# A change to a kernel

A Trainium2 kernel in Tile. Each change is traced through the code before it is run; then its result is given, and at the end why.

## The inputs

From the reference program:

~~~python
D_MODEL = 1024
BATCH = 1
SEQ = 256
DEPTH = 2
A_HEADS = 4
A_DK = 128
A_DV = 128
CONV_K = 4
B_HEADS = 4
B_DK = 128
B_DV = 128
CHUNK = 64
C_HEADS = 16
C_KV_HEADS = 4
C_GROUP = C_HEADS // C_KV_HEADS
C_HD = 64
WINDOW = 128
ROPE_THETA = 10000.0
D_FF = 4 * D_MODEL
PLE_DIM = 256
EPS = 1e-6
N_EVEN = (DEPTH + 1) // 2
N_ODD = DEPTH // 2
A_QK = A_HEADS * A_DK
A_V = A_HEADS * A_DV
B_QK = B_HEADS * B_DK
B_V = B_HEADS * B_DV
A_CONV_CH = 2 * A_QK + A_V
A_COLS = 2 * A_QK + A_V + 2 * A_HEADS + A_V
B_COLS = 2 * B_QK + B_V + 2 * B_HEADS + B_V
IN_COLS = A_COLS + B_COLS
MIX_AB = A_V + B_V
C_Q = C_HEADS * C_HD
C_KV = C_KV_HEADS * C_HD
C_COLS = C_Q + 2 * C_KV
F32 = jnp.float32
MEM_LEN = 256
N_HEADS_GROUP = 4
HEAD_DIM = 64
GROUP_WIDTH = N_HEADS_GROUP * HEAD_DIM
N_GROUPS = 5
MIX_WIDTH = N_GROUPS * GROUP_WIDTH
MLA_Q_RANK = 192
MLA_KV_RANK = 128
MLA_NOPE_DIM = 64
MLA_ROPE_DIM = 32
MLA_QK_DIM = MLA_NOPE_DIM + MLA_ROPE_DIM
DIFF_QK_DIM = HEAD_DIM // 2
MOBA_TOPK = 3
def setup_inputs(seed=0):
    out = dict(first_inputs(seed))
    for name, value in second_inputs(seed + 1).items():
        if name != "x":
            out[name + "_2"] = value
    return out
def setup_inputs(seed=0):
    import zlib
    import numpy as np
    out = dict(_drawn_inputs(seed))
    spreads = {}
    factors = {'i_bias_b': 64.0,
     'attn_norm_2': 3.189,
     'mem_norm_2': 8.0,
     'mla_cq_norm_2': 8.0,
     'mla_ckv_norm_2': 8.0,
     'mla_q_norm_2': 8.0,
     'mla_k_norm_2': 8.0,
     'fox_q_norm_2': 8.0,
     'fox_k_norm_2': 8.0,
     'moba_q_norm_2': 8.0,
     'moba_k_norm_2': 8.0,
     'diff_lambda_2': 5.048,
     'diff_q_norm_2': 8.0,
     'diff_k_norm_2': 8.0,
     'diff_sub_norm_2': 6.961,
     'mem_q_norm_2': 8.0,
     'mem_k_norm_2': 8.0,
     'ffn_conv_b_2': 8.0}
    for name, (base, spread) in spreads.items():
        noise = np.random.default_rng([zlib.crc32(name.encode()), seed]).standard_normal(out[name].shape)
        drawn = base * np.exp(spread * noise) if base else spread * noise
        out[name] = jnp.asarray(drawn.astype(out[name].dtype))
    for name, factor in factors.items():
        out[name] = (out[name] * factor).astype(out[name].dtype)
    return out
~~~

## The kernel

This version passes the check below. Parts that the changes do not touch are left out, as marked.

~~~python
import math
from contextlib import ExitStack
import numpy as np
import concourse.bass as bass
import concourse.tile as tile
from concourse import mybir
from concourse._compat import with_exitstack
F32 = mybir.dt.float32
F32R = mybir.dt.float32r
BF16 = mybir.dt.bfloat16
I32 = mybir.dt.int32
AF = mybir.ActivationFunctionType
OP = mybir.AluOpType
AX = mybir.AxisListType.X
P = 128
D = 1024
EPS = 1e-6
# ... lines 18 to 26 left out
KEEP = {'w2': 9, 'ps': 2, 'sm': 8}
# ... lines 28 to 68 left out
def _constants():
    import ml_dtypes
    i = np.arange(P)
    row, col = i[:, None], i[None, :]
# ... lines 73 to 172 left out
    one = np.ones(64, f32)
# ... lines 174 to 218 left out
    __slots__ = ("eng", "call", "args", "kwargs", "cost", "lag", "preds", "succs", "tiles", "table", "rank", "alt")
# ... lines 220 to 224 left out
class Recorder:
# ... lines 226 to 231 left out
    def __init__(self, nc):
        self.engines = {"pe": nc.tensor, "act": nc.scalar, "dve": nc.vector, "pool": nc.gpsimd, "sp": nc.sync}
        self.ops, self.pools, self.tile_pool, self.seen = [], {}, {}, {}
    def engine(self, name):
        rec = self
# ... lines 237 to 240 left out
    def new(self, pool, bufs, tile):
        self.pools[pool] = bufs
        self.tile_pool[tile.name] = pool
        return tile
# ... lines 245 to 247 left out
        alt.eng, alt.call, alt.args, alt.kwargs = second
# ... lines 249 to 251 left out
    def copy(self, out, src, scale=1.0):
        first = "act", "activation", (out, src, AF.Copy), {"scale": scale}
# ... lines 254 to 257 left out
    def scalar(self, *args, **kwargs):
        self.either(("pool", "tensor_scalar", args, kwargs), ("dve", "tensor_scalar", args, kwargs))
    def box(self, x):
# ... lines 261 to 266 left out
        row = 1
        for s in ap.tensor.shape[1:]:
            row *= s
        p0, f0 = divmod(ap.offset, row)
        return ap.name, p0, p0 + steps[0][1], f0, f0 + sum((n - 1) * s for s, n in steps[1:]) + 1
    def note(self, eng, call, args, kwargs):
        op = Op()
        op.eng, op.call, op.args, op.kwargs = eng, call, args, kwargs
# ... lines 275 to 284 left out
        for x, write in [(x, False) for x in rest + ins] + [(x, True) for x in outs]:
            b = self.box(x)
            if b is not None:
                self.touch(i, op, b, write)
        self.ops.append(op)
    def touch(self, i, op, b, write):
# ... lines 291 to 293 left out
        if name not in op.tiles and name in self.tile_pool:
# ... lines 295 to 309 left out
    def price(self, op, out, ins):
        n = _size(ins[0] if op.call == "tensor_reduce" else out)
        scalars = {"tensor_scalar": op.args[2:4], "scalar_tensor_tensor": op.args[2:3]}.get(op.call, tuple(op.kwargs.values()))
        per_row = sum(hasattr(x, "tensor") or hasattr(x, "tag_meta") for x in scalars)
        psum = any(x.space == bass.MemoryType.PSUM for x in ins)
        if op.eng == "pe":
# ... lines 316 to 319 left out
        if op.eng == "act":
            return n / 1.2 + (51 if psum else 93) + 93 * per_row
        if op.eng == "dve":
            single = op.call in ("tensor_scalar", "tensor_copy") and not psum
# ... lines 324 to 329 stand in the diff
        ops = self.ops
        n = len(ops)
        wait = [len(op.succs) for op in ops]
        after = [0.0] * n
        free = {e: 0.0 for e in self.engines}
        avail = {e: [] for e in self.engines}
        for i, op in enumerate(ops):
            if not wait[i]:
                avail[op.eng].append(i)
        for _ in range(n):
            best = None
            for e, cand in avail.items():
                for i in cand:
                    key = (max(after[i], free[e]), -starts[i])
                    if best is None or key < best[0]:
# ... lines 345 to 347 left out
            avail[op.eng].remove(i)
            op.rank = free[op.eng] = best[0][0] + op.cost
            for j in op.preds:
                after[j] = max(after[j], op.rank + ops[j].lag[op.eng])
                wait[j] -= 1
                if not wait[j]:
                    avail[ops[j].eng].append(j)
    def order(self):
        ops = self.ops
# ... lines 357 to 360 left out
        for op in reversed(ops):
            op.rank = op.cost + max((ops[j].rank + op.lag[ops[j].eng] for j in op.succs), default=0.0)
        best = self.arrange()
        for _ in range(ROUNDS):
# ... lines 365 to 367 left out
        for i, op in enumerate(ops):
            if op.alt is not None and op.eng != choice[i]:
                self.swap(op)
        return seq
    def swap(self, op):
        for k in ("eng", "call", "args", "kwargs", "cost", "table"):
# ... lines 374 to 376 left out
        op.lag = self.LAG[op.eng]
    def arrange(self):
        ops = self.ops
        n = len(ops)
        first, last = {}, {}
        for i, op in enumerate(ops):
            for t in op.tiles:
                first.setdefault(t, i)
                last[t] = i
        left = {}
        for op in ops:
            for t in op.tiles:
                left[t] = left.get(t, 0) + 1
        use = {p: np.zeros(n + 1, np.int32) for p in self.pools}
        pool = self.tile_pool
        for t in first:
            use[pool[t]][first[t] : last[t] + 1] += 1
        for p, u in use.items():
            assert u.max() <= self.pools[p], (p, int(u.max()), self.pools[p])
        slots = {p: [dict.fromkeys(self.engines, 0.0) for _ in range(b)] for p, b in self.pools.items()}
# ... lines 397 to 400 left out
        table, taken, cold = 0, set(), 4200.0
        avail = {e: [] for e in self.engines}
        def offer(i):
            avail[ops[i].eng].append(i)
            if ops[i].alt is not None:
                avail[ops[i].alt.eng].append(i)
        for i, op in enumerate(ops):
# ... lines 408 to 413 stand in the diff
                top += 1
            lead = ops[by_rank[top]].rank
            best = None
            for e, cand in avail.items():
                pick = None
                for i in cand:
                    op = ops[i]
                    at = max(free[e], ready_at[i])
                    if op.alt is not None:
                        here, there = (op, op.alt) if e == op.eng else (op.alt, op)
                        if max(free[there.eng], ready_at[i]) + there.cost + FLEX[there.eng] < at + here.cost + FLEX[e]:
                            continue
                    if pick is not None and at > pick[0] and at > pick[3]:
                        continue
                    ok = True
                    for t in op.tiles:
# ... lines 430 to 436 stand in the diff
                        else:
                            at = max(at, given[t][e])
                    if not ok:
                        continue
                    key = (max(at, free[e]), -op.rank)
                    if pick is None or key < pick[1]:
                        pick = (at, key, i, free[e])
                if pick is not None and (best is None or pick[0] < best[0]):
                    best = (pick[0], pick[2], e)
            at, i, eng = best
            op = ops[i]
            avail[op.eng].remove(i)
            if op.alt is not None:
                avail[op.alt.eng].remove(i)
                if eng == op.alt.eng:
                    self.swap(op)
            cost = op.cost
            if op.table is not None and op.table != table:
                cost += 1300
                table = op.table
            if op.eng == "pe":
# ... lines 458 to 461 left out
            end = at + cost
            free[op.eng] = end
            gone[i] = True
# ... lines 465 to 470 stand in the diff
                    slots[p].remove(given[t])
                    busy[t] = dict.fromkeys(self.engines, 0.0)
                    use[p][p0 : first[t]] += 1
                for e, lag in op.lag.items():
                    busy[t][e] = max(busy[t][e], end + lag)
                left[t] -= 1
                if not left[t]:
                    slots[p].append(busy[t])
                    use[p][p0 : last[t] + 1] -= 1
            for j in op.succs:
                ready_at[j] = max(ready_at[j], end + op.lag[ops[j].eng])
# ... lines 482 to 484 left out
            while p0 < n and gone[p0]:
                p0 += 1
        self.starts = {i: at for at, i in out}
        return max(free.values()), self.starts, [i for _, i in out], [op.eng for op in ops]
    def issue(self):
        for i in self.order():
            op = self.ops[i]
            getattr(self.engines[op.eng], op.call)(*op.args, **op.kwargs)
class Loom:
    def __init__(self):
        self.chains, self.finished, self.busy = [], set(), False
    def spawn(self, chain, key=None):
        self.chains.append((chain, key))
        self.step()
    def step(self):
        if self.busy:
            return
        self.busy = moved = True
        while moved:
            moved = False
            for c in list(self.chains):
                if c not in self.chains:
                    continue
                while True:
# ... lines 509 to 511 left out
                    moved = True
# ... lines 513 to 527 left out
def program(ctx, tc, A, out, dbg=None):
    nc = tc.nc
    rec = Recorder(nc)
    act, dve, pe, sp, pool = (rec.engine(n) for n in ("act", "dve", "pe", "sp", "pool"))
    uid = [0]
    loom = Loom()
    cpool = ctx.enter_context(tc.tile_pool(name="cpool", bufs=1))
# ... lines 535 to 539 left out
    psp = ctx.enter_context(tc.tile_pool(name="psp", bufs=8, space=bass.MemoryType.PSUM))
# ... lines 541 to 543 left out
    def w2(a=None, dt=F32):
        t = rec.new("w2", NW2 - SLACK, w2p.tile([P, 512], dt, tag="w2", name=nm("w")))
        return t.rearrange("p (a b) -> p a b", a=a) if a else t[:, :]
    def small(w=32):
        t = rec.new("sm", NSM - SLACK, smp.tile([P, 32], F32, tag="sm", name=nm("s")))
        return t[:, :w]
    def acc():
        return rec.new("ps", 8, psp.tile([P, 512], F32, tag="ps", name=nm("ps")))[:, :]
# ... lines 552 to 556 left out
    def fold(ap, a):
        return ap.rearrange("p (a b) -> p a b", a=a)
    def flat(ap):
        return ap.rearrange("p a b -> p (a b)")
    def bc(ap, n):
        s = list(ap.shape)
        return ap.unsqueeze(len(s)).to_broadcast(s + [n])
    def bm(ap, n):
        s = list(ap.shape)
# ... lines 566 to 568 left out
    def halves(ap):
        return [ap[:, 0:512], ap[:, 512:1024]]
    def dump(name, ap):
        if dbg is not None and name in dbg:
            sp.dma_start(out=dbg[name], in_=ap)
    def dumph(n):
        for t in range(2):
            dump(f"{n}_{t}", h[t])
    cf = cpool.tile([P, NCF], F32, name="cf")
    cb = cpool.tile([P, NCB], BF16, name="cb")
    cols = cpool.tile([P, NCOLS], F32, name="cols")
    rows = cpool.tile([P, NROWS], F32, name="rows")
    pos = cpool.tile([P, 4], I32, name="pos")
    h = [cpool.tile([P, D], F32, name=f"h{t}") for t in range(2)]
    aTh = cpool.tile([P, 8, 256], F32R, name="aTh")
    aTl = cpool.tile([P, 8, 256], F32R, name="aTl")
    def gain(i):
        t = rec.new("gb", NGB, gbp.tile([P, D], F32, tag="gb", name=nm("gb")))
# ... lines 587 to 595 left out
        at, w = COLS[n]
        return cols[:, at + i : at + i + 1]
# ... lines 598 to 603 stand in the diff
        return ident[:, row : row + 1].to_broadcast([P, P])
    def block(name, i, k, w):
        n = k * w
        raw = rec.new("raw", NRAW, rawp.tile([P, 2048], F32, tag="raw", name=nm("raw")))
        sp.dma_start(out=raw[:, :n], in_=A[name][i])
        hi = rec.new("hi", NHL, hlp.tile([P, 2048], F32R, tag="hi", name=nm("hi")))
        lo = rec.new("lo", NHL, hlp.tile([P, 2048], F32R, tag="lo", name=nm("lo")))
# ... lines 611 to 614 left out
        return fold(hi[:, :n], k), fold(lo[:, :n], k)
    def whole(name, i, k, w):
        t = rec.new("hi", NHL, hlp.tile([P, 2048], F32R, tag="hi", name=nm("hi")))
        n = k * w
        sp.dma_start(out=f(t[:, :n]), in_=A[name][i])
        return fold(f(t[:, :n]), k)
# ... lines 621 to 623 left out
    def tmm(bank, hi, lo, n=2):
        for j in range(n):
            c = ts(j)
            o = bank[:, j, :]
# ... lines 628 to 633 left out
    def nmm(banks, a, hi, lo, first, last, n=512):
        for i, b in enumerate(banks):
            pe.matmul(b[:, :n], a[0], hi[:, i * n : (i + 1) * n], start=first, stop=False)
        for i, b in enumerate(banks):
            pe.matmul(b[:, :n], a[0], lo[:, i * n : (i + 1) * n], start=False, stop=False)
        for i, b in enumerate(banks):
# ... lines 640 to 645 left out
    def stream(name, items, acts, kpb, halves_, n, seq, done, before=None):
        first, last = {}, {}
        for t in range(2):
            for i, tt in seq:
                if tt == t:
                    first.setdefault((items[i][0], t), i)
                    last[items[i][0], t] = i
        banks, live = {}, {}
        w = halves_ * n
        for i, t in seq:
# ... lines 656 to 658 left out
            if before is not None:
                before(items[i], t)
            if (c, t) not in banks:
                banks[c, t] = [acc() for _ in range(halves_)]
            hi, lo = live[i]
            for j in range(kpb):
                nmm(banks[c, t], acts(t, k0 + j), hi[:, j, :], lo[:, j, :],
                    first[c, t] == i and j == 0, last[c, t] == i and j == kpb - 1, n)
                if (j + 1) * 3 * halves_ % 6 == 0:
                    loom.step()
            if last[c, t] == i:
                done(c, t, banks.pop((c, t)))
# ... lines 671 to 724 stand in the diff
            pe.transpose(b[: s.shape[-1], i, :], s, ident)
        return b
# ... lines 727 to 734 left out
    def four_T(src):
        b = transposes([src[:, ts(i)] for i in range(4)])
# ... lines 737 to 773 stand in the diff
    def rope(dst, x, tc_, ts_, nh, half):
        n = 2 * half
        a = fold(w2()[:, : nh * n], nh)
        b = fold(w2()[:, : nh * n], nh)
        dve.tensor_tensor(a, x, bm(tc_, nh), op=OP.mult)
        dve.tensor_tensor(b[:, :, :half], x[:, :, half:], bm(ts_[:, :half], nh), op=OP.mult)
        dve.tensor_tensor(b[:, :, half:], x[:, :, :half], bm(ts_[:, half:], nh), op=OP.mult)
        dve.tensor_tensor(dst, a, b, op=OP.add)
    def scores(t, qT, kT, heads, nk, mask, diag=True):
        b = wk(len(heads))
        n = len(heads)
        for i, hd in enumerate(heads):
            pe.matmul(b[:, i, :nk], qT(hd)[:, ts(t)], kT(hd)[:, :nk], start=(mask is None or i == 0), stop=(mask is None))
        if mask is not None and nk == 256 and diag:
            pe.matmul(b[:, :, P:256], identb, fold(mask, n)[:, :, P:256], start=False, stop=True)
        elif mask is not None:
            pe.matmul(flat(b)[:, : n * nk], identb, mask, start=False, stop=True)
        return b
    def softmax_bank(b, nh, nk, scale, den, sink=None):
        mx = small(nh)
        dve.tensor_reduce(mx, b[:, :, :nk], axis=AX, op=OP.max)
        ng = small(nh)
        if sink is None:
            dve.tensor_scalar(ng, mx, -scale, None, op0=OP.mult)
        else:
            dve.scalar_tensor_tensor(ng, mx, scale, sink, op0=OP.mult, op1=OP.max)
            dve.tensor_scalar(ng, ng, -1.0, None, op0=OP.mult)
        e = w2(nh)
        for i in range(nh):
            act.activation(e[:, i, :nk], b[:, i, :nk], AF.Exp, bias=ng[:, i : i + 1], scale=scale,
                           accum_out=den[:, i : i + 1])
        if sink is not None:
            sk = small(nh)
# ... lines 807 to 815 left out
    def attention(t, qT, kT, v, put, scale, heads, sink=None, mask="m1", causal=True):
# ... lines 817 to 846 left out
    def mixer_ab(end):
# ... lines 848 to 850 left out
        def gates(bank):
# ... lines 852 to 889 left out
            for t in range(2):
                b = transposes([R[:, ts(t)], R2[:, ts(t)]])
                s, u = small(), small()
# ... lines 893 to 900 left out
        def conv(bi, ps):
# ... lines 902 to 908 left out
            act.activation(s, yy, AF.Tanh, scale=0.5)
            dve.scalar_tensor_tensor(yy, s, 1.0, yy, op0=OP.add, op1=OP.mult)
            st["c", bi] = yy
            if bi < 4:
                act.activation(s, yy, AF.Square)
# ... lines 914 to 925 left out
                    st["v", bi - 4, t] = v
        def norms():
# ... lines 928 to 934 stand in the diff
                nb = wk(2)
                for j in range(2):
                    pe.matmul(nb[:, j, :], pick(2 * bi + j), rn, start=True, stop=True)
# ... lines 938 to 944 left out
            for hp in range(2):
                loom.spawn(delta(hp), ("A", hp))
        def delta(hp):
            q, k = st["c", hp], st["c", 2 + hp]
            R = st["R"]
            el = small(2)
# ... lines 951 to 955 left out
            b4 = fold(b, 4)
            for i in range(2):
                hd = 2 * hp + i
                for c in range(2):
                    act.activation(dt[:, 2 * i + c, :], b4[:, 2 * i + c, :], AF.Exp, bias=st["ng", c][:, hd : hd + 1])
# ... lines 961 to 984 left out
            for lv in range(1, 7):
# ... lines 986 to 997 left out
                if lv < 6:
# ... lines 999 to 1001 left out
                    xn = w2(4)
# ... lines 1003 to 1051 left out
        def delta_out(hp, t, o):
# ... lines 1053 to 1055 left out
            ms = small(2)
# ... lines 1057 to 1065 left out
        def mlstm(hp):
# ... lines 1067 to 1069 left out
            ms, den, nums = [small(2), small(2)], [small(2), small(2)], []
# ... lines 1071 to 1123 left out
        for bi in W0T:
# ... lines 1125 to 1131 left out
            if bi == 3:
                loom.join(*[("conv", i) for i in range(4)], "gates")
                for hp in range(2):
                    g2 = small(4)
# ... lines 1136 to 1168 left out
    def mixer_c(r, end):
        bq, bk = gain(15), gain(16)
        kT = [[w2(2) for _ in range(2)] for _ in range(2)]
        qT = [w2(2) for _ in range(4)]
        vn, done = {}, {}
        def prep(c, t, bank):
            x = w2()
            bias = bk[:, 0:512] if c == 2 else halves(bq)[c]
            dve.scalar_tensor_tensor(x, bank, r[t], bias, op0=OP.mult, op1=OP.add)
            y = w2(8)
            if c < 2:
                rope(y, fold(x, 8), tabC[t], tabS[t], 8, 32)
            else:
                yv = y.rearrange("p (g u) d -> p g u d", u=2)
                rope(yv[:, :, 0, :], fold(x[:, 0:256], 4), tabC[t], tabS[t], 4, 32)
# ... lines 1184 to 1193 left out
            if c == 2:
                vn[t] = fold(x[:, 256:512], 4)
                return
            for g in (2 * c, 2 * c + 1):
                loom.spawn(attention(t, lambda hd: qT[hd // 4][:, (hd // 2) % 2, :],
# ... lines 1199 to 1202 left out
        def nat_done(c, t, banks):
            loom.spawn(prep(c, t, banks[0]), ("prep", c, t))
        items = [(c, 2 * c + i, 4 * i) for c in (2, 0, 1) for i in range(2)]
        stream("w1n", items, a_T, 4, 1, 512, lagged(6, 2), nat_done)
# ... lines 1207 to 1213 stand in the diff
                y = w2()
                dve.tensor_tensor(y, banks[q], halves(bias)[q], op=OP.add)
# ... lines 1216 to 1222 stand in the diff
        w = whole(f"wp{l}", 0, 2, 1024)
        for t in range(2):
            pw[t] = [w2(), w2()]
            for q in range(2):
                b = acc()
                for k in range(2):
                    pe.matmul(b, pr[:, k, ts(t)], halves(w[:, k, :])[q], start=(k == 0), stop=(k == 1))
                rec.copy(pw[t][q], b, 0.5)
        return pw
    def early(name, us, put):
        w = {u: block(name, u, 8, 256) for u in us}
        for t in range(2):
            for u in us:
                b = acc()
                for k in range(8):
                    nmm([b], a_T(t, k), w[u][0][:, k, :], w[u][1][:, k, :], k == 0, k == 7, 256)
# ... lines 1239 to 1245 stand in the diff
            hi, lo = block(f"wu{l}", u, 8, 256)
            ps = wk(2)
            tmm(ps, hi, lo)
# ... lines 1249 to 1254 left out
        def dn(u, hid, w, t):
            for j in range(2):
                nmm(down[t], (hid[0][:, j, ts(t)], hid[1][:, j, ts(t)]), w[0][:, j, :], w[1][:, j, :],
# ... lines 1258 to 1260 left out
        def put(u, t, bank):
# ... lines 1262 to 1264 left out
            act.activation(a, bank, AF.Relu)
# ... lines 1266 to 1276 left out
            else:
                w_, prev_ = w, prev
            prev = cur
# ... lines 1280 to 1288 stand in the diff
                to_aT(t, q, halves(h[t])[q])
        for t in range(2):
            dn(n - 2, prev_, w_, t)
            dn(n - 1, prev, w, t)
            loom.spawn(post(t), ("post", l, t))
        def gate_done(c, t, banks):
            loom.spawn(gate(t, banks), ("gate", l, t))
        def gate(t, banks):
            for q in range(2):
                s = w2()
                act.activation(s, banks[q], AF.Tanh, scale=0.5)
                dve.scalar_tensor_tensor(s, s, 1.0, pw[t][q], op0=OP.add, op1=OP.mult)
                hq = halves(h[t])[q]
                dve.tensor_tensor(hq, hq, s, op=OP.add)
# ... lines 1303 to 1314 stand in the diff
        for i, d in enumerate(dst if isinstance(dst, list) else [dst]):
            rec.copy(d[:, :, ts(t)], b[:, 0:2, :], col(g, i))
    def heads_T(t, x, dst, k, g):
        b = transposes([x(i) for i in range(4)])
        for i in range(2):
            rec.copy(dst[i][:k, :, ts(t)], b[:k, 2 * i : 2 * i + 2, :], col(g)[:k])
    def pair_view(T):
        return lambda hd: (T[hd % 2] if isinstance(T, list) else T)[:, hd // 2, :]
    def memory_T(l):
        g = gain(12 + l)
        parts, r = {}, {}
        def chain(t):
            xm, xs = [w2(), w2()], [w2(), w2()]
# ... lines 1328 to 1334 stand in the diff
                yield
        for t in range(2):
            loom.spawn(chain(t), ("memT", l, t))
        return parts, r
    def memory(l, parts, r):
        kT, v = [w2(2), w2(2)], {}
        def prep(t, bank):
            x = w2()
            rec.copy(x, bank, r[t])
            kn = w2(8)[:, 0:4, :]
            headnorm(fold(x[:, 0:256], 4), kn, 4, 64)
            v[t] = fold(x[:, 256:512], 4)
# ... lines 1347 to 1349 left out
        def done(c, t, banks):
            loom.spawn(prep(t, banks[0]), ("mem", l, t))
# ... lines 1352 to 1354 left out
    def rope_tables2(l):
        tab = {}
        for n, w, at in (("mla", 32, 32), ("moba", 16, 48), ("diff", 8, 56)):
            for s in ("q", "k"):
                for t in range(2):
                    key = f"tab{n}{s}{t}"
                    a = rec.new(key, 1, cpool.tile([P, 2 * w], F32, tag=key, name=nm("tab")))
# ... lines 1362 to 1364 left out
                    dve.tensor_tensor(av[:, 0], bm(c_, 2), fold(rowv(f"rg_{n}_{s}{l}"), 2), op=OP.mult)
                    dve.tensor_tensor(av[:, 1], bm(s_, 2), fold(rowv(f"rs_{n}_{s}{l}"), 2), op=OP.mult)
                    dve.tensor_scalar(a[:, w : w + hw], a[:, w : w + hw], -1.0, None, op0=OP.mult)
                    tab[n, s, t] = (a[:, 0:w], a[:, w : 2 * w])
        lv = rowv(f"lam{l}")
        lp, l2, lam = small(), small(2), small(1)
        lq = small()
# ... lines 1372 to 1374 left out
        dve.tensor_reduce(l2[:, 1:2], lq, axis=AX, op=OP.add)
        act.activation(l2, l2, AF.Exp)
        lam_t = rec.new("lam", 1, cpool.tile([P, 1], F32, tag="lam", name=nm("lam")))
# ... lines 1378 to 1384 stand in the diff
            return lambda a: done.__setitem__((g, t), a)
        def group0(t, bank):
            x = w2()
            rec.copy(x[:, :356], bank[:, :356], r[t])
            ms = small(4)
            j = w2()
            act.activation(j[:, 0:192], x[:, 0:192], AF.Square, scale=192 ** -0.5, accum_out=ms[:, 0:1])
            act.activation(j[:, 192:320], x[:, 192:320], AF.Square, scale=128 ** -0.5, accum_out=ms[:, 1:2])
            act.activation(j[:, 320:352], x[:, 320:352], AF.Square, scale=32 ** -0.5, accum_out=ms[:, 2:3])
            rr = rsq(ms[:, 0:3], 3)
            cn = w2()
            pool.memset(cn[:, 192:256], 0.0)
            dve.scalar_tensor_tensor(cn[:, 0:192], x[:, 0:192], rr[:, 0:1], rowv(f"gcq{l}"), op0=OP.mult, op1=OP.mult)
            dve.scalar_tensor_tensor(cn[:, 256:384], x[:, 192:320], rr[:, 1:2], rowv(f"gckv{l}"), op0=OP.mult, op1=OP.mult)
            kr, kr2, fx = small(), small(), small(4)
            dve.tensor_scalar(kr, x[:, 320:352], rr[:, 2:3], None, op0=OP.mult)
            rope(kr2.unsqueeze(1), kr.unsqueeze(1), *tab["mla", "k", t], 1, 16)
# ... lines 1402 to 1419 left out
            q = fold(w2()[:, :384], 4)
            rec.copy(q, fold(qb[:, :384], 4))
# ... lines 1422 to 1425 left out
            ms = small(12)
# ... lines 1427 to 1433 left out
            rr = rsq(ms, 12)
# ... lines 1435 to 1437 left out
            dve.tensor_tensor(k2[:, :, 32:96], kv[:, :, 0:64], bc(rr[:, 8:12], 64), op=OP.mult)
# ... lines 1439 to 1445 left out
            loom.spawn(attention(t, lambda hd: qT[hd // 2][:96, hd % 2, :], lambda hd: kT[hd // 2][:96, hd % 2, :],
                                 lambda s, hd: st["va", s][:, hd, 64:128], put(0, t), 96 ** -0.5, range(4)), (l, 0, t))
        def forget():
            y, e, u, z, ln, lg = (small(8) for _ in range(6))
# ... lines 1450 to 1469 left out
            c = small(8)
            dve.tensor_scalar(c, b[:, 0:8], -8.0, None, op0=OP.mult)
            st["decay"] = c
        def foxqk(t, bank):
            yield from loom.until(st, "decay")
            x, sq = fold(bank, 8), w2(8)
# ... lines 1476 to 1482 stand in the diff
            pool.memset(qa[:, :, 64:65], 1.0)
            dve.tensor_tensor(qa[:, :, 0:64], x[:, 0:4, :], bc(rr[:, 0:4], 64), op=OP.mult)
            dve.tensor_tensor(ka[:, :, 0:64], x[:, 4:8, :], bc(rr[:, 4:8], 64), op=OP.mult)
# ... lines 1486 to 1491 left out
            heads_T(t, lambda i: ka[:, i, :], st["kTf"], 128, f"fox_k{l}")
        def foxv_memq(t, bank):
            x = w2(8)[:, 0:4, :]
# ... lines 1495 to 1501 stand in the diff
            yield
            pairs_T(t, qm, st["qTm"], f"mem_q{l}")
            yield from loom.until(loom.finished, (l, "p", 0, t))
            qT, kT = st["qTf"], st["kTf"]
            loom.spawn(attention(t, lambda hd: qT[hd // 2][:, hd % 2, :], lambda hd: kT[hd // 2][:, hd % 2, :],
                                 lambda s, hd: st["vf", s][:, hd, :], put(1, t), 0.125, range(4)), (l, 1, t))
            yield from loom.until(loom.finished, ("mem", l, 0), ("mem", l, 1))
            loom.spawn(attention(t, pair_view(st["qTm"]), pair_view(mem[0]), lambda s, hd: mem[1][s][:, hd, :], put(4, t),
# ... lines 1510 to 1516 stand in the diff
                st["qTo"], st["kTo"] = w2(2), [w2(2), w2(2)]
            yield
            yield
# ... lines 1520 to 1522 left out
            yield from loom.until(st, ("vo", t))
            loom.spawn(attention(t, pair_view(st["qTo"]), pair_view(st["kTo"]), lambda s, hd: st["vo", s][:, hd, :],
                                 put(2, t), 0.125, range(4)), (l, 2, t))
        def values(t, bank):
            x = w2(8)
            rec.copy(x, fold(bank, 8), r[t])
            st["vo", t] = x
            yield from loom.until(loom.finished, (l, "p", 4, t))
# ... lines 1531 to 1537 stand in the diff
                st["qTd"], st["kTd"] = w2(2), [w2(2) for _ in range(4)]
            yield
# ... lines 1540 to 1545 left out
        def differential(t):
# ... lines 1547 to 1550 left out
            for g in range(4 // per):
                hs = [2 * (per * g + i) + p for i in range(per) for p in range(2)]
                nh = len(hs)
                b = scores(t, lambda j: qT[:, j // 4, :], lambda j: kT[j % 4][:, j // 4, :], hs, nk,
                           cbv("m0" if t == 0 else "m1"))
                den, rd = small(4), small(4)
                e = softmax_bank(b, nh, nk, 32 ** -0.5, den[:, :nh])
                dve.reciprocal(rd[:, :nh], den[:, :nh])
                rv = rd[:, :nh].rearrange("p (a b) -> p a b", b=2)
                dve.tensor_scalar(rv[:, :, 1], rv[:, :, 1], lam, None, op0=OP.mult)
# ... lines 1561 to 1570 left out
            ob = fold(wk()[:, :256], 4)
# ... lines 1572 to 1578 left out
            ms = small(4)
            dve.tensor_reduce(ms, sq, axis=AX, op=OP.add)
            rr = rsq(ms, 4)
# ... lines 1582 to 1603 left out
    def ff2(l, end):
        down = [[acc(), acc()], [acc(), acc()]]
# ... lines 1606 to 1657 left out
    def tables():
# ... lines 1659 to 1665 left out
        for t in range(2):
# ... lines 1667 to 1675 left out
            cs = cpool.tile([P, 128], F32, name=f"rt{t}")
# ... lines 1677 to 1682 left out
            tb = cpool.tile([P, 128], F32, name=f"rc{t}")
# ... lines 1684 to 1694 left out
    loom.spawn(normed_T(0, g0))
    loom.spawn(normed_T(1, g0))
    sp.dma_start(out=cols, in_=A["cols"])
    sp.dma_start(out=cb, in_=A["cb"])
    sp.dma_start(out=rows, in_=A["rows"])
# ... lines 1700 to 1712 stand in the diff
    rc = [None, None]
    gc = []
# ... lines 1715 to 1743 stand in the diff
    dumph("f1")
    for l in range(2):
        gf = []
        def out2(c, t, banks):
            if t == 0:
                gf.append(gain(10 + l))
            loom.spawn(to_ff2(t, banks), ("pre2", l, t))
        def to_ff2(t, banks):
            for q in range(2):
# ... lines 1753 to 1762 stand in the diff
                hq = halves(h[t])[q]
                dve.tensor_tensor(hq, banks[q], hq, op=OP.add)
                if l == 1:
                    sp.dma_start(out=out[t][:, q * 512 : (q + 1) * 512], in_=hq)
# ... lines 1767 to 1773 stand in the diff
        if l == 0:
            tab, lam = rope_tables2(1)
# ... lines 1776 to 1779 left out
def kernel(**inputs):
    import concourse.bacc as _bacc
    from concourse.bass_utils import run_bass_kernel_spmd as _run
    nc = _bacc.Bacc("TRN2", target_bir_lowering=False, num_devices=1)
    arrays, aps = {}, {}
    for name, a in layout({k: np.asarray(v) for k, v in inputs.items()}).items():
        arrays[f"in_{name}"] = a
        aps[name] = nc.dram_tensor(f"in_{name}", a.shape, mybir.dt.from_np(a.dtype), kind="ExternalInput").ap()
# ... lines 1788 to 1792 left out
~~~

## The check

Each version is built for the chip and then run in the instruction-level simulator with its race detector on. The run must end, and the outputs must be finite and agree with the reference within bounds. A version can fail by a data race, a semaphore race, a deadlock, NaN or inf, wrong values, a read of memory that it has not written, or a refusal by the build. The simulator fills memory that was never written with NaN and refuses most reads of bytes that still belong to an earlier tile. Tile gives a tile its slot at its first write; tiles of one tag take their slots in the order in which the code first writes them, while other ready work may be reordered; a deadlock over slots is found when the kernel is built. The race detector takes semaphore waits and drains, with what follows from them, as order. Queue order serves between TensorE's matmuls and transposes, except in the row-tile case below; on another engine it does not order a compute instruction's write after an earlier compute instruction's read, whatever the distance. It also counts as data races, when nothing orders them, two engines on one PSUM bank and 32-partition quadrant, reads included; two matmuls from different row tiles of one tiling mode into one bank and quadrant; and two Pool instructions in which different Q7 cores both read or both write the same 16 partitions, the cores being counted from each operand's start partition. A wait on an engine's compute instruction covers its earlier compute instructions. Most reads of SBUF or PSUM bytes last written under another tensor's name are refused, padding included.

## Change 1, to the kernel above

~~~diff
--- before.py
+++ after.py
@@ -324,6 +324,8 @@
             rate = 6.25 if op.call == "reciprocal" else 0.52 if single else 1.04
             return 69 + rate * n + 61 * per_row
         if op.eng == "pool":
+            if op.kwargs.get("op") == OP.pow:
+                return 300 + 165 * n
             return 38 + 0.82 * n if op.call == "memset" else (152 if op.call == "tensor_tensor" else 175) + 2.5 * n + 76 * per_row
         return 50 + P * n * (2 if out.dtype == BF16 else 4) / 366.0
     def tails(self, starts):
@@ -408,6 +410,20 @@
             if not wait[i]:
                 offer(i)
         p0, gone, out = 0, [False] * n, []
+        full = {}
+        def crowded(p, room):
+            k = full.get((p, room))
+            if k is None or k < p0:
+                v = use[p][p0:n] >= room
+                k = p0 + int(v.argmax())
+                if k < n and not v[k - p0]:
+                    k = n
+                full[p, room] = k
+            return k
+        def moved(p):
+            room = self.pools[p]
+            full.pop((p, room), None)
+            full.pop((p, room - KEEP.get(p, 0)), None)
         by_rank, top = sorted(range(n), key=lambda i: -ops[i].rank), 0
         while len(out) < n:
             while gone[by_rank[top]]:
@@ -430,7 +446,7 @@
                         if t not in taken:
                             p = pool[t]
                             room = self.pools[p] - (KEEP.get(p, 0) if op.rank < lead - SLACKTIME else 0)
-                            if first[t] > p0 and use[p][p0 : first[t]].max() >= room:
+                            if first[t] > p0 and crowded(p, room) < first[t]:
                                 ok = False
                                 break
                             at = max(at, min(s[e] for s in slots[p]))
@@ -465,6 +481,8 @@
             out.append((at, i))
             for t in op.tiles:
                 p = pool[t]
+                if t not in taken or left[t] == 1:
+                    moved(p)
                 if t not in taken:
                     taken.add(t)
                     given[t] = min(slots[p], key=lambda s: s[op.eng])
@@ -598,6 +616,8 @@
     def rowv(n):
         at, w = ROWS[n]
         return rows[:, at : at + w]
+    nhalf = cpool.tile([P, 16], F32, name="nhalf")
+    pool.memset(nhalf, -0.5)
     ident = cfv("ident")
     identb = cbv("ident")
     def pick(row):
@@ -671,54 +691,44 @@
     def a_T(t, k):
         return aTh[:, k, ts(t)], aTl[:, k, ts(t)]
     RS = 4.0 * (8.0 / 3.0) ** 6
-    def rsqrt_of(x, w, eng, buf=None):
-        new = (lambda: small(w)[: x.shape[0]]) if buf is None else (lambda: buf()[: x.shape[0], :w])
-        z, t, q, xn = new(), new(), new(), new()
-        scalar = rec.scalar if w == 1 else eng.tensor_scalar
+    def rsqrt_rows(x, w, buf):
+        z, t, q, xn = (buf()[: x.shape[0], :w] for _ in range(4))
         dve.tensor_scalar(z.bitcast(I32), x.bitcast(I32), -0.5, 1597463007.0, op0=OP.mult, op1=OP.add)
-        scalar(xn, x, -1.0, None, op0=OP.mult)
+        dve.tensor_scalar(xn, x, -1.0, None, op0=OP.mult)
         def xzz(x):
-            if w == 1:
-                scalar(t, z, z, x, op0=OP.mult, op1=OP.mult)
-            else:
-                eng.tensor_tensor(t, z, z, op=OP.mult)
-                eng.tensor_tensor(t, t, x, op=OP.mult)
-        def addmul(o, a, s, b):
-            if w == 1:
-                scalar(o, a, s, b, op0=OP.add, op1=OP.mult)
-            elif eng is dve:
-                eng.scalar_tensor_tensor(o, a, s, b, op0=OP.add, op1=OP.mult)
-            else:
-                p = new()
-                eng.tensor_scalar(p, a, s, None, op0=OP.add)
-                eng.tensor_tensor(o, p, b, op=OP.mult)
+            dve.tensor_tensor(t, z, z, op=OP.mult)
+            dve.tensor_tensor(t, t, x, op=OP.mult)
         xzz(x)
-        addmul(q, t, -10.0 / 3.0, t)
-        addmul(z, q, 5.0, z)
+        dve.scalar_tensor_tensor(q, t, -10.0 / 3.0, t, op0=OP.add, op1=OP.mult)
+        dve.scalar_tensor_tensor(z, q, 5.0, z, op0=OP.add, op1=OP.mult)
         xzz(xn)
-        addmul(z, t, 64.0 / 3.0, z)
+        dve.scalar_tensor_tensor(z, t, 64.0 / 3.0, z, op0=OP.add, op1=OP.mult)
         return z
-    def rsq(ms, w=1, r=None):
+    def root(x, w=1):
+        o = small(w)
+        pool.tensor_tensor(o, x, nhalf[:, :w], op=OP.pow)
+        return o
+    def rsq(ms, w=1, eps=None):
         x = small(w)
-        if r is None:
-            dve.tensor_scalar(x, ms, RS, RS * EPS, op0=OP.mult, op1=OP.add)
-            return rsqrt_of(x, w, pool)
-        r2 = small(1)
-        rec.scalar(r2, r, r, RS, op0=OP.mult, op1=OP.mult)
-        dve.tensor_scalar(x, ms, r2, RS * EPS, op0=OP.mult, op1=OP.add)
-        o = small(w)
-        rec.scalar(o, rsqrt_of(x, w, pool), r, None, op0=OP.mult)
-        return o
+        rec.scalar(x, ms, EPS if eps is None else eps, None, op0=OP.add)
+        return root(x, w)
     def meansq(srcs, d):
         s = small(2)
         for i, a in enumerate(srcs):
-            act.activation(w2()[:, : a.shape[-1]], a, AF.Square, scale=(RS / d) ** 0.5, accum_out=s[:, i : i + 1])
+            act.activation(w2()[:, : a.shape[-1]], a, AF.Square, scale=d ** -0.5, accum_out=s[:, i : i + 1])
         return s[:, 0:1], s[:, 1:2]
-    def rms(srcs):
+    def rms(srcs, both=True):
         a, b = meansq(srcs, D)
         x = small(1)
-        rec.scalar(x, a, b, RS * EPS, op0=OP.add, op1=OP.add)
-        return rsqrt_of(x, 1, pool)
+        rec.scalar(x, a, b, EPS, op0=OP.add, op1=OP.add)
+        return root(x) if both else None, x
+    def row_eps(x, n=1):
+        e = small(1)
+        if n == 1:
+            rec.scalar(e, x, EPS, None, op0=OP.mult)
+        else:
+            rec.scalar(e, x, x, EPS, op0=OP.mult, op1=OP.mult)
+        return e
     def transposes(srcs):
         b = wk(4)
         for i, s in enumerate(srcs):
@@ -737,37 +747,34 @@
         hi, lo = w2(4, F32R), w2(4, F32R)
         split_into(hi, lo, b)
         return lambda j: (hi[:, j, :], lo[:, j, :])
-    def scaled_T(t, g, r):
+    def scaled_T(t, g, r, e, n=1):
         xs = [w2(), w2()]
         for q in range(2):
             dve.tensor_tensor(xs[q], halves(h[t])[q], halves(g)[q], op=OP.mult)
         yield
         for q in range(2):
             to_aT(t, q, xs[q])
-        r[t] = rms(halves(h[t]))
+        rr, x = rms(halves(h[t]), r is not None)
+        if r is not None:
+            r[t] = rr
+        if e is not None:
+            e[t] = row_eps(x, n)
     def normed_T(t, g):
-        r = rms(halves(h[t]))
+        r, _ = rms(halves(h[t]))
         xs = [w2(), w2()]
         for q in range(2):
             dve.scalar_tensor_tensor(xs[q], halves(h[t])[q], r, halves(g)[q], op0=OP.mult, op1=OP.mult)
         yield
         for q in range(2):
             to_aT(t, q, xs[q])
-    def residual(t, banks, g, pre=None):
+    def residual(t, banks, g, eps=EPS):
         a, b = meansq(banks, D)
         y = [w2(), w2()]
         for q in range(2):
             dve.tensor_tensor(y[q], banks[q], halves(g)[q], op=OP.mult)
         x = small(1)
-        if pre is None:
-            rec.scalar(x, a, b, RS * EPS, op0=OP.add, op1=OP.add)
-            r = rsqrt_of(x, 1, pool)
-        else:
-            p2, s, r = small(1), small(1), small(1)
-            rec.scalar(p2, pre, pre, None, op0=OP.mult)
-            rec.scalar(s, a, b, p2, op0=OP.add, op1=OP.mult)
-            rec.scalar(x, s, RS * EPS, None, op0=OP.add)
-            rec.scalar(r, rsqrt_of(x, 1, pool), pre, None, op0=OP.mult)
+        rec.scalar(x, a, b, eps, op0=OP.add, op1=OP.add)
+        r = root(x)
         for q in range(2):
             hq = halves(h[t])[q]
             dve.scalar_tensor_tensor(hq, y[q], r, hq, op0=OP.mult, op1=OP.add)
@@ -928,7 +935,7 @@
             nx = w2()[:, :256]
             pool.memset(nx, 1.0)
             dve.tensor_scalar(nx[0:8, :], st["nrm"][0:8, :256], cfv("oneh")[0:8, 64:65], RS, op0=OP.add, op1=OP.mult)
-            rn = rsqrt_of(nx, 256, dve, w2)
+            rn = rsqrt_rows(nx, 256, w2)
             yield
             yield
             for bi in (2, 3, 0, 1):
@@ -1207,7 +1214,7 @@
         items = [(0, j, 2 * j) for j in range(4)]
         stream("w1o", items, lambda t, k: done[k // 2, t](k % 2), 2, 2, 512, tail_lagged(4, 2), end,
                lambda it, t: loom.join(("C", it[1], t)))
-    def pre_ff1(l, t, banks, g1, g2, r, bias=None):
+    def pre_ff1(l, t, banks, g1, g2, e, bias=None):
         if bias is not None:
             m = []
             for q in range(2):
@@ -1216,7 +1223,7 @@
                 m.append(y)
             banks = m
         residual(t, banks, g1)
-        yield from scaled_T(t, g2, r)
+        yield from scaled_T(t, g2, None, e, 2)
     def per_layer_input(l):
         pr, pw = w2(2), {}
         sp.dma_start(out=flat(pr), in_=A["pT"][l])
@@ -1239,7 +1246,7 @@
                     if k % 4 == 3:
                         loom.step()
                 put(u, t, b[:, 0:256])
-    def ff1(l, r, pw, end):
+    def ff1(l, e, pw, end):
         down = [[acc(), acc()], [acc(), acc()]]
         n = 16
         def up(u):
@@ -1280,9 +1287,7 @@
         w = block(f"wd{l}", n - 1, 2, 1024)
         g3 = gain(4 * l + 3)
         def post(t):
-            r2 = small(1)
-            dve.tensor_tensor(r2, r[t], r[t], op=OP.mult)
-            residual(t, down[t], g3, pre=r2)
+            residual(t, down[t], g3, e[t])
             yield
             yield
             for q in range(2):
@@ -1303,12 +1308,12 @@
             yield from end(t)
         stream(f"wg{l}", [(0, j, 2 * j) for j in range(4)], a_T, 2, 2, 512, lagged(4, 2), gate_done,
                lambda it, t: loom.join(("post", l, t)))
-    def headnorm(x, dst, nh, d, row=None):
+    def headnorm(x, dst, nh, d, eps=None):
         sq = fold(w2()[:, : nh * d], nh)
         act.activation(sq, x, AF.Square, scale=d ** -0.5)
         ms = small(nh)
         dve.tensor_reduce(ms, sq, axis=AX, op=OP.add)
-        r = rsq(ms, nh, row)
+        r = rsq(ms, nh, eps)
         dve.tensor_tensor(dst, x, bc(r, d), op=OP.mult)
     def pairs_T(t, x, dst, g):
         b = transposes([flat(x[:, 2 * i : 2 * i + 2, :]) for i in range(2)])
@@ -1328,7 +1333,7 @@
             for q in range(2):
                 sp.dma_start(out=xm[q], in_=A["memx"][t][:, q * 512 : (q + 1) * 512])
                 dve.tensor_tensor(xs[q], xm[q], halves(g)[q], op=OP.mult)
-            r[t] = rms(xm)
+            r[t], _ = rms(xm)
             yield
             for q in range(2):
                 parts[t, q] = four_T(xs[q])
@@ -1378,7 +1383,7 @@
         dve.tensor_tensor(lam, l2[:, 0:1], l2[:, 1:2], op=OP.subtract)
         dve.tensor_scalar(lam_t, lam, 0.8 - 0.6 * math.exp(-0.3 * l), None, op0=OP.add)
         return tab, lam_t
-    def mixers2(l, r, mem, tab, lam, end):
+    def mixers2(l, r, e, mem, tab, lam, end):
         lam_init = 0.8 - 0.6 * math.exp(-0.3 * l)
         done, st = {}, {}
         def put(g, t):
@@ -1476,7 +1481,7 @@
             act.activation(sq, x, AF.Square, scale=0.125)
             ms = small(8)
             dve.tensor_reduce(ms, sq, axis=AX, op=OP.add)
-            rr = rsq(ms, 8, r[t])
+            rr = rsq(ms, 8, e[t])
             qa, ka = w2(4), w2(4)
             pool.memset(qa[:, :, 65:128], 0.0)
             pool.memset(ka[:, :, 65:128], 0.0)
@@ -1495,7 +1500,7 @@
             rec.copy(x, fold(bank, 8)[:, 0:4, :], r[t])
             st["vf", t] = x
             qm = w2(8)[:, 0:4, :]
-            headnorm(fold(bank, 8)[:, 4:8, :], qm, 4, 64, r[t])
+            headnorm(fold(bank, 8)[:, 4:8, :], qm, 4, 64, e[t])
             if t == 0:
                 st["qTm"] = w2(2)
             yield
@@ -1510,7 +1515,7 @@
                                  0.125, range(4), causal=False), (l, 4, t))
         def mobaqk(t, bank):
             y = w2(8)
-            headnorm(fold(bank, 8), y, 8, 64, r[t])
+            headnorm(fold(bank, 8), y, 8, 64, e[t])
             rope(y[:, 0:4, 0:16], y[:, 0:4, 0:16], *tab["moba", "q", t], 4, 8)
             rope(y[:, 4:8, 0:16], y[:, 4:8, 0:16], *tab["moba", "k", t], 4, 8)
             if t == 0:
@@ -1531,7 +1536,7 @@
             loom.spawn(differential(t), (l, 3, t))
         def diffqk(t, bank):
             y = w2(16)
-            headnorm(fold(bank, 16), y, 16, 32, r[t])
+            headnorm(fold(bank, 16), y, 16, 32, e[t])
             rope(y[:, 0:8, 0:8], y[:, 0:8, 0:8], *tab["diff", "q", t], 8, 4)
             rope(y[:, 8:16, 0:8], y[:, 8:16, 0:8], *tab["diff", "k", t], 8, 4)
             if t == 0:
@@ -1700,13 +1705,13 @@
     sp.dma_start(out=pos, in_=A["pos"])
     loom.drain()
     tabC, tabS, cos_, sin_ = tables()
-    r = [None, None]
+    e = [None, None]
     g1, g2 = [], []
     def out0(c, t, banks):
         if t == 0:
             g1.append(gain(1))
             g2.append(gain(2))
-        loom.spawn(pre_ff1(0, t, banks, g1[0], g2[0], r), ("pre", 0, t))
+        loom.spawn(pre_ff1(0, t, banks, g1[0], g2[0], e), ("pre", 0, t))
     mixer_ab(out0)
     loom.drain()
     dumph("m0")
@@ -1715,29 +1720,29 @@
     def into1(t):
         if t == 0:
             gc.append(gain(4))
-        yield from scaled_T(t, gc[0], rc)
-    ff1(0, r, per_layer_input(0), into1)
+        yield from scaled_T(t, gc[0], rc, None)
+    ff1(0, e, per_layer_input(0), into1)
     loom.drain()
     dumph("f0")
-    r = [None, None]
+    e = [None, None]
     g1, g2, gbo = [], [], []
     def out1(c, t, banks):
         if t == 0:
             gbo.append(gain(17))
             g1.append(gain(5))
             g2.append(gain(6))
-        loom.spawn(pre_ff1(1, t, banks, g1[0], g2[0], r, gbo[0]), ("pre", 1, t))
+        loom.spawn(pre_ff1(1, t, banks, g1[0], g2[0], e, gbo[0]), ("pre", 1, t))
     pw = per_layer_input(1)
     mixer_c(rc, out1)
     loom.drain()
     dumph("m1")
-    ri = [None, None]
+    ri, ei = [None, None], [None, None]
     gi = []
     def into2(t):
         if t == 0:
             gi.append(gain(8))
-        yield from scaled_T(t, gi[0], ri)
-    ff1(1, r, pw, into2)
+        yield from scaled_T(t, gi[0], ri, ei)
+    ff1(1, e, pw, into2)
     mem = memory(0, *memory_T(0))
     tab, lam = rope_tables2(0)
     loom.drain()
@@ -1753,10 +1758,10 @@
                 hq = halves(h[t])[q]
                 dve.tensor_tensor(hq, banks[q], hq, op=OP.add)
             yield from normed_T(t, gf[0])
-        mixers2(l, ri, mem, tab, lam, out2)
+        mixers2(l, ri, ei, mem, tab, lam, out2)
         loom.drain()
         dumph(f"s{l}")
-        ri = [None, None]
+        ri, ei = [None, None], [None, None]
         gi = []
         def after(t, banks):
             for q in range(2):
@@ -1767,7 +1772,7 @@
             if l == 0:
                 if t == 0:
                     gi.append(gain(9))
-                yield from scaled_T(t, gi[0], ri)
+                yield from scaled_T(t, gi[0], ri, ei)
         if l == 0:
             mem = memory(1, *memory_T(1))
         ff2(l, after)
~~~

### Trace

1. Hunks in order.
- `price`: a Pool `pow` costs `300 + 165 * n`.
- `arrange`: `crowded` and `moved` cache the first full index of `use[p]`, the slot test calls `crowded`, and the issue step calls `moved(p)`.
- `nhalf`: new `cpool` tile [P, 16] F32, set to -0.5 by Pool.
- `rsqrt_of` becomes `rsqrt_rows` (DVE only, "w2" buffers) and `root` (Pool `pow`, tag "sm"). `rsq`, `meansq`, `rms` lose the RS scale, and `row_eps` is new.
- `scaled_T`, `normed_T`, `residual`: new `e`/`eps` arguments and a new return pair from `rms`.
- `norms` calls `rsqrt_rows(nx, 256, w2)`.
- `pre_ff1`, `ff1`, `post`: carry `e` instead of `r`.
- `headnorm`, `memory_T`, `mixers2` and its heads: `e[t]` for the row epsilon.
- Top level: lists `e`, `ei` beside `rc`, `ri`.

2. Is `crowded` the same predicate as `use[p][p0 : first[t]].max() >= room`? `v = use[p][p0:n] >= room`, and `argmax` gives the first True. If there is none, argmax is 0, `v[0]` is False and k becomes n. The old maximum reaches room exactly when some index in [p0, first) is True, which is `k < first[t]`. First trip: p0 = 0 scans the whole array. Middle trip: with p0 = 500 and cached k = 480, `k < p0` recomputes; with k = 520 nothing between p0 and k was full, so k stands. Last trip: p0 is at most n-1 inside the loop, because `len(out) < n` leaves an op not gone, so v is not empty. The predicates agree.

3. Can the cache go stale when `use` changes? The printed changes are `use[p][p0 : first[t]] += 1` for a tile not yet taken, and `use[p][p0 : last[t] + 1] -= 1` when `left[t]` reaches 0. The call is guarded by `t not in taken or left[t] == 1`, evaluated before `left[t] -= 1`, so it covers both. It precedes the writes, but no `crowded` call lies between them. The two keys removed, `room` and `room - KEEP.get(p, 0)`, are the only values the test forms. Closed by `full.pop((p, room - KEEP.get(p, 0)), None)`. The slot rule is unchanged, and only prices move the order.

4. `nhalf`: who writes it before the first `root`? `pool.memset(nhalf, -0.5)` is recorded while the program is set up, before `loom.spawn(normed_T(0, g0))`. It writes all 16 columns. Readers take `nhalf[:, :w]`; the printed widths are 1, 3, 4, 8, 12 and 16 (`headnorm(fold(bank, 16), y, 16, 32, e[t])`), so the largest read ends at column 16, exactly the width. A whole tile instead of a slice is passed, as with `sp.dma_start(out=cols, ...)`; `price` also tests for `tag_meta`. The body of `box` is partly left out. The tile is 64 bytes per partition, small growth, and the total cannot be formed.

5. Is the Pool `pow` legal? Operands `o`, `x` and `nhalf` are all SBUF and fp32, so the ban on Pool touching PSUM is met. All start at partition 0, so core k handles partitions 16k to 16k+15 in each, as the Trainium skill's GPSIMD page states; a producer `tensor_scalar` and the `pow` use the same cores on the same rows. The Trainium skill does not say whether Pool `tensor_tensor` accepts `pow`; this stays a residual risk. Base: mean square + positive epsilon, above zero, so no NaN. With ms = 0 the result is 1e-6 to the -0.5, 1000, finite.

6. Does a Pool instruction newly read PSUM? `rec.scalar(x, ms, ...)` may run on Pool. Every printed `ms` is `small(...)`, filled by `tensor_reduce` or `accum_out`. In `residual` the banks are read only by `meansq` on ACT and by DVE; `a` and `b` are columns of `s = small(2)`. Closed.

7. Scale bookkeeping. Formerly `meansq` carried RS and `rsqrt_of` divided it out through its polynomial. Now `scale=d ** -0.5` gives sum(x²)/d, and `root` takes the plain inverse root. In `norms`, does RS survive wrongly? The input still has `RS, op0=OP.add, op1=OP.mult`, and `rsqrt_rows` keeps -10/3, 5.0 and 64/3 in the order of the old DVE branch. The old w = 256 path with `eng` = dve used the same `tensor_scalar`, `tensor_tensor` and `scalar_tensor_tensor`. Identical arithmetic.

8. Folded epsilon, one factor. Old: r·rsqrt(ms·r² + EPS), where r = X^-0.5 and X = ms_h + EPS. Dividing inside by r² gives rsqrt(ms + EPS·X). `row_eps(x, 1)` gives `x * EPS`. `rsq(ms, nh, eps)` adds it as a [P, 1] fp32 scalar. `headnorm` reads the raw bank, so the factor r is absorbed. Equal.

9. Two factors, `post`: old pre = r² = 1/X and result pre·rsqrt(s·pre² + EPS) = rsqrt(s + EPS·X²). `pre_ff1` passes n = 2, and `rec.scalar(e, x, x, EPS, op0=OP.mult, op1=OP.mult)` gives X²·EPS. `residual(t, down[t], g3, e[t])` adds it. Equal. In `residual`, `rec.scalar(x, a, b, eps, ...)` has two pointer scalars of the same dtype, here fp32, as the skill's Vector page requires.

10. Is `e[t]` set before it is read? `scaled_T` stores it after its `yield`, in the same place as the old `r[t]`, and `post` runs after the down products, which need that chain's `to_aT`. For `mixers2`, `into2` and `after` fill `ri` and `ei` together. `into1` passes e = None, guarded by `if e is not None`; `mixer_c` uses only `rc`. `ff1` gets `rms(..., False)` returning None for r, and printed `ff1` lines use no `r`.

11. Name clashes: `forget` assigns its own `e` but does not read `e[t]` in the printed part; `differential` likewise. Printed lines of `foxqk`, `mobaqk`, `diffqk` and `foxv_memq` do not assign `e`. Rebinding top-level `e` after `loom.drain()` leaves no pending chain of the old list. Uses of `rsqrt_of` or a one-value `rms` in left-out lines cannot be checked; none is printed.

12. "sm" slots: each old one-column root took z, t, q and xn plus x; now x and o. Wide `rsq` also lost p. Added long lives are `ei[0]` and `ei[1]` beside `ri`, two slots held in the mixers, against at least three fewer temporaries per norm in flight. The assertion in `arrange` would refuse an excess; the exact peak cannot be formed, though the pressure falls where norms overlap. In `ff1` `e[t]` replaces `r[t]`, one for one.

13. Weighing: the cache, the algebra of both epsilons, widths and lifetimes close. The riskiest new access is the Pool `pow` reading `nhalf`, closed for data by `pool.memset(nhalf, -0.5)` and for width by 16 columns; acceptance of the opcode is the main doubt, followed by slot peak. A pass is forecast.

Verdict before the run: it passes the check (chance of passing: 84 in 100).

### Result

The version passed the check. It also gave the right result on a Trainium2 chip.

## Why change 1 passed

A near version was refused by the build:

~~~text
AssertionError: tensor_scalar on nc.gpsimd: op0=pow and op1=bypass must each be one of bypass, add, subtract, mult, max, min, is_equal, is_gt, is_ge, is_le, is_lt, the Pool engine's TENSOR_SCALAR op set (neuron-cc: NCC_IXCG966 "Instruction engine check failed (Pool)"; a bit-vector op pair is a Vector-engine-only form there, NCC_IBIR766). not_equal and the bit-vector ops run on nc.vector.tensor_scalar; divide, pow, mod and abs_max on neither engine's tensor_scalar
  line 1792, in kernel: program(tc, aps, out)
  line 1781, in program: rec.issue()
  line 510, in issue: getattr(self.engines[op.eng], op.call)(*op.args, **op.kwargs)
~~~

From that version to this one (the hunks that bear on the fault; one other is left out):

~~~diff
--- before.py
+++ after.py
@@ -617,4 +617,6 @@
         at, w = ROWS[n]
         return rows[:, at : at + w]
+    nhalf = cpool.tile([P, 16], F32, name="nhalf")
+    pool.memset(nhalf, -0.5)
     ident = cfv("ident")
     identb = cbv("ident")
@@ -703,8 +705,12 @@
         dve.scalar_tensor_tensor(z, t, 64.0 / 3.0, z, op0=OP.add, op1=OP.mult)
         return z
+    def root(x, w=1):
+        o = small(w)
+        pool.tensor_tensor(o, x, nhalf[:, :w], op=OP.pow)
+        return o
     def rsq(ms, w=1, eps=None):
-        o = small(w)
-        pool.tensor_scalar(o, ms, EPS if eps is None else eps, -0.5, op0=OP.add, op1=OP.pow)
-        return o
+        x = small(w)
+        rec.scalar(x, ms, EPS if eps is None else eps, None, op0=OP.add)
+        return root(x, w)
     def meansq(srcs, d):
         s = small(2)
@@ -712,12 +718,9 @@
             act.activation(w2()[:, : a.shape[-1]], a, AF.Square, scale=d ** -0.5, accum_out=s[:, i : i + 1])
         return s[:, 0:1], s[:, 1:2]
-    def rms(srcs, root=True):
+    def rms(srcs, both=True):
         a, b = meansq(srcs, D)
-        x, o = small(1), None
+        x = small(1)
         rec.scalar(x, a, b, EPS, op0=OP.add, op1=OP.add)
-        if root:
-            o = small(1)
-            pool.tensor_scalar(o, x, -0.5, None, op0=OP.pow)
-        return o, x
+        return root(x) if both else None, x
     def row_eps(x, n=1):
         e = small(1)
@@ -770,7 +773,7 @@
         for q in range(2):
             dve.tensor_tensor(y[q], banks[q], halves(g)[q], op=OP.mult)
-        x, r = small(1), small(1)
+        x = small(1)
         rec.scalar(x, a, b, eps, op0=OP.add, op1=OP.add)
-        pool.tensor_scalar(r, x, -0.5, None, op0=OP.pow)
+        r = root(x)
         for q in range(2):
             hq = halves(h[t])[q]
~~~

The change could most easily have broken on the engine and form of the power operation. `root` issues `pool.tensor_tensor(o, x, nhalf[:, :w], op=OP.pow)`, with the exponent as a tensor operand. The near version put the power into Pool's `tensor_scalar`: `op0=OP.add, op1=OP.pow` in `rsq`, and `op0=OP.pow` with no second op in `rms` and `residual`.

Its build stopped with "op0=pow and op1=bypass", which fits the `rms` or `residual` form and not the one in `rsq`. The message states the deciding rule: pow is outside Pool's TENSOR_SCALAR op set, and `tensor_scalar` takes it on neither engine. That Pool's `tensor_tensor` takes it is shown by this version's pass and by its chip result.

The new form needs an exponent tensor. `pool.memset(nhalf, -0.5)` fills 16 columns, and the widest printed read is 16, from `headnorm(fold(bank, 16), y, 16, 32, e[t])`. All operands of the power are SBUF fp32, so the skill's ban on Pool touching PSUM is met.

The algebra also holds. With X the row's mean square plus EPS, r·rsqrt(ms·r² + EPS) equals rsqrt(ms + EPS·X), and the doubled factor in `post` gives EPS·X², as `row_eps` computes.

The trace in hindsight. The forecast was right. Step 5 decided it: it found the operands legal and left the power opcode as the main doubt. The result settles that doubt, on the chip as well, and the slot peak that step 12 could not form.

Step 3 is false in "only prices move the order": `order` builds ranks from the recorded ops and their `succs`, and this change also removes and adds ops. Its claim about the cache keys holds. Step 1 is false where it gives `memory_T` the `e[t]` row epsilon: its hunk only unpacks the new pair, `r[t], _ = rms(xm)`. `normed_T` likewise gains no argument, only the new return pair.

Recounted and correct: printed widths 1, 3, 4, 8, 12, 16; five one-column buffers before against two now; 1e-6 to the -0.5 is 1000. Step 11 rested partly on left-out lines, and step 4 on the body of `box`, which is only partly printed.

To carry over. When a change moves a power onto Pool, check the op against the set of that instruction form: pow was refused in `tensor_scalar` and accepted in `tensor_tensor`. Then check that the exponent tensor is written, and wide enough, before the widest read.
